# A change to a kernel

A Trainium2 kernel in raw Bass. Each change is traced through the code before it is run; then its result is given, and at the end why.

## The inputs

From the reference program:

~~~python
D_MODEL = 1024
BATCH = 1
SEQ = 512
DEPTH = 1
DEC_BATCH = 8
DEC_SEQ = 8
PAST_LEN = 4096
PAGE_SIZE = 128
N_BRANCH = 4
BR_WIDTH = D_MODEL // 2
SGU_GROUPS = 4
SGU_CHUNK = 128
SGU_GDIM = BR_WIDTH // SGU_GROUPS
LRU_HEADS = 4
LRU_HDIM = BR_WIDTH // LRU_HEADS
CONV_W = 4
LRU_C = 8.0
POOL_WINDOWS = (2, 4, 8, 16)
POOL_GROUPS = len(POOL_WINDOWS)
POOL_GDIM = BR_WIDTH // POOL_GROUPS
POOL_BUF = max(POOL_WINDOWS) - 1
HG_HEADS = 4
HG_DK = BR_WIDTH // HG_HEADS
HG_DV = BR_WIDTH // HG_HEADS
HG_CHUNK = 64
N_MEM = 256
X_HEADS = 4
X_HDIM = D_MODEL // X_HEADS
N_EXPERTS = 16
N_GROUPS = 4
EXPERTS_PER_GROUP = N_EXPERTS // N_GROUPS
TOP_K = 2
D_EXPERT = D_MODEL // 2
DN_ALPHA = (2 * DEPTH) ** 0.25
DN_BETA = (8 * DEPTH) ** -0.25
LN_EPS = 1e-5
RMS_EPS = 1e-6
SPLIT_POINTS = tuple(BR_WIDTH * k for k in range(1, 10))
IN_WIDTH = 9 * BR_WIDTH + N_BRANCH * D_MODEL
kernel_name = 'hybrid_gated_sgu_rglru_pool_hgrn2_moe_step'
~~~

The reference program's inputs, by name, type and shape:

~~~text
x_prompt: float32 [1, 512, 1024]
x_sample: float32 [8, 8, 1024]
mem_prompt: float32 [1, 256, 1024]
cache_mem_k: float32 [1, 8, 256, 4, 256]
cache_mem_v: float32 [1, 8, 256, 4, 256]
state_conv: float32 [1, 8, 3, 512]
state_rglru: float32 [1, 8, 512]
state_pool: float32 [1, 8, 15, 512]
state_hgrn: float32 [1, 8, 4, 128, 128]
ln_in_g: float32 [1024]
ln_in_b: float32 [1024]
w_in: float32 [1, 1024, 8704]
b_in: float32 [1, 8704]
sgu_ln_g: float32 [1, 512]
sgu_ln_b: float32 [1, 512]
sgu_w: float32 [1, 4, 128, 128]
sgu_b: float32 [1, 4, 128]
conv_w: float32 [1, 4, 512]
conv_b: float32 [1, 512]
lru_wr: float32 [1, 4, 128, 128]
lru_br: float32 [1, 512]
lru_wi: float32 [1, 4, 128, 128]
lru_bi: float32 [1, 512]
lru_lambda: float32 [1, 512]
pool_w: float32 [1, 4, 128, 128]
pool_b: float32 [1, 512]
pool_scale: float32 [1, 512]
hgrn_lb: float32 [1, 512]
hgrn_norm_g: float32 [1, 128]
w_branch: float32 [1, 4, 512, 1024]
w_out: float32 [1, 1024, 1024]
x_wq: float32 [1, 1024, 1024]
x_wk: float32 [1, 1024, 1024]
x_wv: float32 [1, 1024, 1024]
x_wo: float32 [1, 1024, 1024]
ln_g: float32 [1, 3, 1024]
ln_b: float32 [1, 3, 1024]
router_w: float32 [1024, 16]
router_b: float32 [16]
e_wg: float32 [1, 16, 1024, 512]
e_wu: float32 [1, 16, 1024, 512]
e_wd: float32 [1, 16, 512, 1024]
~~~

## The kernel

This version passes the check below. Parts that the changes do not touch are left out, as marked.

~~~python
from contextlib import ExitStack
import numpy as np
import concourse.bass as bass
from concourse import mybir
F32 = mybir.dt.float32
I32 = mybir.dt.int32
ALU = mybir.AluOpType
ACT = mybir.ActivationFunctionType
AX = mybir.AxisListType.X
D = 1024
W = 512
TP = 512
NSEQ, LSEQ = 8, 8
TS = NSEQ * LSEQ
T = TP + TS
P = 128
KD = D // P
KW = W // P
TILES = [P] * (TP // P) + [TS]
NT = len(TILES)
HALF = T // 2
PP = HALF * 2 - TP
PH = HALF - PP
# ... lines 24 to 72 left out
def psum_schedule():
    uses, count = {}, [0] * 8
    def add(name, bank):
        uses[name] = (bank, count[bank])
        count[bank] += 1
# ... lines 78 to 91 left out
    merge_base = None
    for step in mixer_steps():
        if step[0] == "merge":
            merge_base = merge_base or list(count)
# ... lines 96 to 135 left out
    return uses, merge_base, moe_base
# ... lines 137 to 139 left out
    return out
def mixer_steps():
    steps = [("z", "i", t, 0) for t in range(NT)]
    steps += [("z", g, h, n) for h in range(KW) for g in ("q", "f") for n in range(2)]
    rest = [("z", g, j, n) for g, j in z_units() for n in range(1 if g == "v" else 2)]
    own = [("hgrn", what, h) for h in range(KW) for what in ["prep", "keys", "state", "diag"]
           + [f"lev{n}" for n in range(len(LEVELS) + 2)] + ["out", "norm"]]
    while rest or own:
        if own:
            steps.append(own.pop(0))
        if rest:
            steps.append(rest.pop(0))
    units = [("merge", i, u) for i in range(PEEL) for u in range(16)]
    def merge(count):
        for _ in range(count):
# ... lines 155 to 173 stand in the diff
        steps.append(("sgu", "out", j))
    merge(len(units))
    steps.append(("states",))
    return steps
def step_units(step):
    if step[0] == "z":
        return [f"{step[1]}{step[2]}_{step[3]}"]
    if step[0] == "hgrn":
        what, h = step[1], step[2]
        if what == "keys":
            return [f"kdT{h}", f"kdS{h}"]
        if what == "state":
            return [f"U{h}", f"US{h}a", f"US{h}b"]
        if what == "diag":
            return [f"L{h}d", f"M{h}d"]
# ... lines 189 to 200 left out
    if step[1] != "product":
        return []
    return [f"{name}{step[2]}" for name in {"pool": ("pp", "ps"), "lru": ("rp", "ip", "rs"), "sgu": ("gp", "gs")}[step[0]]]
def weight_plan():
# ... lines 205 to 211 left out
    before = len(plan)
    plan += [(f"merge{i}_{k}", 1, f"mp{i}_{MERGE_LAST[k]}" if i < PEEL else None) for i in range(4) for k in range(6)]
# ... lines 214 to 217 left out
    for n, (name, dmas, last) in enumerate(plan):
        landed[n % RING] += 16 * dmas
        out.append((name, n % RING, landed[n % RING], last))
# ... lines 221 to 223 left out
def trunk(nc, x_p, x_s, mem, ck, cv, st_conv, st_h, st_pool, st_hg, ln_in_g, ln_in_b, w_in, b_in, sgu_g, sgu_b_ln,
# ... lines 225 to 227 left out
    uses, merge_base, moe_base = psum_schedule()
    steps = mixer_steps()
# ... lines 230 to 235 left out
    with ExitStack() as ctx:
        base = 16512
        def place(name, at, shape, dtype=F32):
            size = int(np.prod(shape[1:]))
            assert base + 4 * (at + size) <= 229344, name
            return nc.alloc_sbuf_tensor_at(name, shape, dtype, offset=base + 4 * at, align_bytes=4)
        def sem(name):
            return ctx.enter_context(nc.semaphore(name))
# ... lines 244 to 246 left out
        mer = place("mer", 26112, [P, KD, T])
        q_all = place("q_all", 26112, [P, KW, T])
        f_all = place("f_all", 28416, [P, KW, T])
        v_tok = place("v_tok", 30720, [P, NT, W])
        i_tok = place("i_tok", 33280, [P, NT, W])
        lng = place("lng", 35840, [P, D])
        lnb = place("lnb", 36864, [P, D])
        s_old = place("s_old", 35840, [P, NSEQ, P])
        s_new = place("s_new", 36864, [P, NSEQ, P])
        cst = place("cst", 37888, [P, C_N])
        pc = place("pc", 40520, [P, 120])
        wr = place("wr", 40640, [P, KW, P])
        wi = place("wi", 41152, [P, KW, P])
        wp = place("wp", 41664, [P, KW, P])
        swT = place("swT", 42176, [P, KW, P])
        sbT = place("sbT", 42688, [P, KW, TS])
        x_tok = place("x_tok", 42944, [P, NT, D])
        tmp = place("tmp", 42944, [P, 6, T])
# ... lines 265 to 270 stand in the diff
        bias_v = place("bias_v", 51628, [P, W])
        vm = place("vm", 52140, [P, 4, P])
        pst = place("pst", 52652, [P, KW, NSEQ * POOL_BUF])
        h0 = place("h0", 53132, [P, KW, NSEQ])
        mem_tok = place("mem_tok", 16896, [P, 2, D])
        memT = place("memT", 18944, [P, KD, NMEM])
        par = place("par", 20992, [P, P])
        raw_pool = place("raw_pool", 21120, [P, W])
        raw_conv = place("raw_conv", 21632, [P, W])
        raw_h = place("raw_h", 22144, [P, W])
        raw_sw = place("raw_sw", 22656, [P, KW, P])
        raw_sb = place("raw_sb", 23168, [P, KW, TS])
        k_stage = place("k_stage", 30720, [P, 2, D])
        v_stage = place("v_stage", 32768, [P, 2, D])
        small = place("small", 53164, [P, 44])
        st_out = place("st_out", 30720, [P, 3, W])
# ... lines 287 to 291 left out
        gate = place("gate", 33280, [P, 2, HALF])
        prod = place("prod", 33856, [P, 2, HALF])
# ... lines 294 to 328 left out
        bank = [ctx.enter_context(nc.psum_tensor(f"bank{b}", [P, 512], F32)) for b in range(8)]
        full = [sem(f"bank{b}_full") for b in range(8)]
        free = [sem(f"bank{b}_free") for b in range(8)]
        passed = sem("loop_wait_passed")
        landed = [sem(f"ring{k}_landed") for k in range(RING)]
        def acquire(eng, name):
            b, n = uses[name]
            if n:
                eng.wait_ge(free[b], n)
            return bank[b], full[b]
# ... lines 339 to 341 left out
        def plain_wait(eng, semaphore, value):
# ... lines 343 to 351 left out
        def arrived(eng, name):
            b, n = uses[name]
            eng.wait_ge(full[b], n + 1)
            return bank[b], free[b]
# ... lines 356 to 365 left out
        hg_vm, hg_sub, hg_exp, hg_x, hg_att, hg_rs, hg_done = (
# ... lines 367 to 373 left out
        v_normed, st_cols, sgu_done = sem("spatial_values_normed"), sem("state_columns"), sem("sgu_done")
        mer_add = sem("merge_added")
# ... lines 376 to 400 left out
        def _(sp):
            sp.dma_start(mem_tok[:], mem[0].rearrange("(m p) n -> p m n", p=P)).then_inc(mem_landed, 16)
            def slot_free(n):
                if n >= RING:
                    last = chunks[n - RING][3]
                    if last is None:
# ... lines 407 to 409 left out
                        sp.wait_ge(full[b], merge_base[b] + 8 * i + u // 2 + 1)
# ... lines 411 to 457 left out
            with sp.Fori(PEEL + 1, 4) as i:
                for k in range(6):
                    u = MERGE_LAST[k]
                    b = 2 + u % 2
                    loop_wait(sp, full[b], i * 8 + (merge_base[b] - 8 + u // 2 + 1))
# ... lines 463 to 498 left out
        def _(act):
            seen = [0]
            def link(ins):
                seen[0] += 1
                ins.then_inc(act_step, 1)
                act.wait_ge(act_step, seen[0])
# ... lines 505 to 534 left out
            def z_out(step):
                _, g, j, half = step
# ... lines 537 to 547 left out
                at = half * HALF
                if g == "xb":
                    if half == 0:
                        act.activation(xpad[:, j, 3:3 + HALF], ps[:, 0:HALF], fn, bias=b).then_inc(fr, 1)
                    else:
                        act.activation(xpad[:, j, 3 + HALF:3 + TP], ps[:, 0:PH], fn, bias=b)
                        dst = xpad[:, j, 3 + TP:].rearrange("p (b t) -> p b t", b=NSEQ)[:, :, 3:]
                        act.activation(dst, ps[:, PH:HALF].rearrange("p (b t) -> p b t", b=NSEQ), fn, bias=b).then_inc(fr, 1)
# ... lines 556 to 558 left out
                act.activation(dst[:, at:at + HALF], ps[:, 0:HALF], fn, bias=b).then_inc(fr, 1)
            def hgrn(what, h):
                if what == "prep":
                    if h:
                        act.wait_ge(hg_done, h)
# ... lines 564 to 566 left out
                    for half in range(2):
                        released(act, f"f{h}_{half}")
                    act.activation(tmp[:, 3], f, ACT.Sigmoid, scale=-1.0)
                    link(act.activation(tmp[:, 1], f, ACT.Abs))
                    link(act.activation(tmp[:, 1], tmp[:, 1], ACT.Exp, scale=-1.0))
                    act.activation(tmp[:, 4], tmp[:, 1], ACT.Ln, bias=small[:, 33:34]).then_inc(hg_ln, 1)
                elif what == "keys":
                    act.wait_ge(hg_b, h + 1)
                    act.activation(tmp[:, 1], tmp[:, 0], ACT.Exp).then_inc(hg_e, 1)
                    act.wait_ge(hg_d, h + 1)
                    act.activation(tmp[:, 4], tmp[:, 4], ACT.Exp).then_inc(hg_k, 1)
                    copy_out(f"kdT{h}", kdT[:, 0:4, :], (0, 512))
                    copy_out(f"kdS{h}", kdT[0:TS, 4, :], (0, P), TS)
                elif what.startswith("lev") and int(what[3:]) < len(LEVELS):
# ... lines 581 to 583 left out
                    e = tmp[:, 1 if int(what[3:]) % 2 == 0 else 4, 0:size]
                    act.activation(e, e, ACT.Exp).then_inc(hg_exp, 1)
                elif what == "out":
                    for name, a, b in ((f"OP{h}", 0, TP), (f"OS{h}", TP, T)):
                        ps, fr = arrived(act, name)
                        act.activation(tmp[:, 1, a:b], ps[:, 0:b - a], ACT.Copy)
                        act.activation(tmp[:, 4, a:b], ps[:, 0:b - a], ACT.Square).then_inc(fr, 1)
                elif what == "norm":
                    for name, a, b in ((f"SP{h}", 0, TP), (f"SS{h}", TP, T)):
                        ps, fr = arrived(act, name)
                        act.activation(tmp[:, 4, a:b], ps[:, 0:b - a], ACT.Ln, bias=small[:, 32:33],
                                       scale=1.0 / P).then_inc(fr, 1)
                    released(act, f"SP{h}")
                    released(act, f"SS{h}")
                    act.activation(tmp[:, 4], tmp[:, 4], ACT.Exp, scale=-0.5).then_inc(hg_rs, 1)
            def released(eng, name):
                b, n = uses[name]
                eng.wait_ge(free[b], n + 1)
            def lru(what, j):
# ... lines 603 to 610 stand in the diff
                    act.wait_ge(lr_u, 1)
                    act.activation(small[:, 20:24], small[:, 8:12], ACT.Ln).then_inc(lr_l, 1)
                for name, row, dst in ((f"rp{j}", PAR_BR, 1), (f"ip{j}", PAR_BI, 2)):
                    ps, fr = arrived(act, name)
                    act.activation(tmp[:, dst, 0:TP], ps[:, :], ACT.Sigmoid, bias=pc[:, row + j:row + j + 1]).then_inc(fr, 1)
                ps, fr = arrived(act, f"rs{j}")
                act.activation(tmp[:, 1, TP:T], ps[:, 0:TS], ACT.Sigmoid, bias=pc[:, PAR_BR + j:PAR_BR + j + 1])
                act.activation(tmp[:, 2, TP:T], ps[:, TS:2 * TS], ACT.Sigmoid,
                               bias=pc[:, PAR_BI + j:PAR_BI + j + 1]).then_inc(fr, 1)
                for name in (f"rp{j}", f"ip{j}", f"rs{j}"):
                    released(act, name)
                act.wait_ge(lr_c0, 2)
                link(act.activation(tmp[:, 3], tmp[:, 1], ACT.Exp, scale=pc[:, 109 + j:110 + j]))
                act.activation(tmp[:, 1], tmp[:, 1], ACT.Tanh, scale=pc[:, 113 + j:114 + j]).then_inc(lr_a, 1)
            def merge_unit(wait, i, u):
                d = (u // 4) * 2 + (u % 4) // 2
                b = u % 2
                wait(act, full[b], i * 8 + (merge_base[b] + u // 2 + 1))
                wait(act, free[2 + b], i * 8 + (merge_base[2 + b] + u // 2))
                col = i * (-8) + (PAR_BIN + GZ * KW + 8 * 3 + d)
                act.activation(gate[:, b, :], bank[b][:, 0:HALF], ACT.Sigmoid,
                               bias=pc[:, bass.ds(col, 1)]).then_inc(free[b], 1)
            for step in steps:
                if step[0] == "z":
                    z_out(step)
                elif step[0] == "hgrn":
                    hgrn(step[1], step[2])
                elif step[0] == "lru":
                    lru(step[1], step[2])
                elif step[0] == "merge":
                    if step == ("merge", 0, 0):
                        act.wait_ge(hg_done, KW)
                    merge_unit(plain_wait, step[1], step[2])
                elif step == ("sgu", "norm", 0):
# ... lines 645 to 647 left out
                elif step[0] == "states":
                    for k, (name, rows) in enumerate((("oc", 36), ("op", 120), ("oq", 15))):
                        copy_out(name, st_out[0:rows, k, :], (0, 512), rows)
            with act.Fori(PEEL, 4) as i:
                for u in range(16):
                    merge_unit(loop_wait, i, u)
# ... lines 654 to 660 left out
            for c in range(4):
                for n in range(4):
                    copy_out(f"q{c}{n}", qT[:, 2 * c + n // 2, (n % 2) * HALF:(n % 2) * HALF + HALF], (0, HALF))
# ... lines 664 to 691 left out
            def turn_rows(n_expr, u):
                loop_wait(act, full[2], n_expr + (moe_base[2] + 1))
                act.activation(xgT[:, u, 0:4, :], bank[2][:, :].rearrange("p (a b) -> p a b", a=4), ACT.Copy).then_inc(free[2], 1)
            act.wait_ge(full[2], moe_base[2] + 1)
            act.activation(xgT[:, 0, 0:4, :], bank[2][:, :].rearrange("p (a b) -> p a b", a=4), ACT.Copy).then_inc(free[2], 1)
# ... lines 697 to 699 left out
            with act.Fori(0, MOE_T // 2) as i:
                for u in range(2):
                    with act.If(i * 2 + u < used):
                        n = i * 2 + u
                        loop_wait(act, full[0], i * 2 + (moe_base[0] + u + 1))
                        act.activation(hs[:, u, :], bank[0][:, :], ACT.Silu).then_inc(free[0], 1)
                        turn_rows(i * 2 + (u + 1), 1 - u)
                        loop_wait(act, full[4], i * 2 + (moe_base[4] + u + 1))
                        act.activation(hT[:, u], bank[4][:, :].rearrange("p (a b) -> p a b", a=4), ACT.Copy).then_inc(free[4], 1)
                        loop_wait(act, full[5], i * 2 + (moe_base[5] + u + 1))
                        loop_wait(act, ys_stored[u], i * 16 + 16)
                        act.activation(y_out[:, u, 0:512], bank[5][:, :], ACT.Copy).then_inc(free[5], 1)
                        loop_wait(act, free[5], i * 2 + (moe_base[5] + u + 1))
                        loop_wait(act, free[6], i * 2 + (moe_base[6] + u + 1))
# ... lines 714 to 719 left out
        def _(pe):
# ... lines 721 to 723 left out
            def released(name):
                b, n = uses[name]
                pe.wait_ge(free[b], n + 1)
# ... lines 727 to 788 left out
            def z_mm(step):
                _, g, j, half = step
# ... lines 791 to 804 left out
                for k in range(KD):
                    m = mm(ps[:, 0:HALF], slot_k8(slot)[:, k, at:at + P], xT[:, k, half * HALF:half * HALF + HALF],
                           k == 0, k == KD - 1)
                m.then_inc(fu, 1)
            def hgrn(what, h):
                hc = slice(P * h, P * h + P)
                if what == "keys":
                    pe.wait_ge(hg_kd, h + 1)
                    ps, fu = acquire(pe, f"kdT{h}")
                    for c in range(4):
                        m = pe.transpose(ps[:, P * c:P * c + P], tmp[:, 4, P * c:P * c + P], ident)
                    m.then_inc(fu, 1)
                    ps, fu = acquire(pe, f"kdS{h}")
                    pe.transpose(ps[0:TS, 0:P], tmp[:, 4, TP:T], ident).then_inc(fu, 1)
                elif what == "state":
# ... lines 820 to 832 left out
                elif what == "diag":
                    pe.wait_ge(hg_ln, h + 1)
                    for half in range(2):
                        released(f"q{h}_{half}")
                    level(f"L{h}d", f"M{h}d", tmp[:, 3], q_all[:, h])
                elif what.startswith("lev"):
                    n = int(what[3:]) - 1
                    if 0 <= n < len(LEVELS):
                        pe.wait_ge(hg_x, len(LEVELS) * h + n + 1)
                        x = tmp[:, 2 if n % 2 == 0 else 5]
                        level(f"L{h}{n}", f"M{h}{n}" if LEVELS[n] <= 4 else None, x, x)
                elif what == "out":
# ... lines 845 to 861 left out
                elif what == "norm":
# ... lines 863 to 866 left out
                    mm(ps[:, :], ones, tmp[:, 4, 0:TP], True, True).then_inc(fu, 1)
                    ps, fu = acquire(pe, f"SS{h}")
                    mm(ps[:, 0:TS], ones, tmp[:, 4, TP:T], True, True).then_inc(fu, 1)
# ... lines 870 to 882 left out
            def merge_unit(wait, i, u):
                d, half, gk, pk = (u // 4) * 2 + (u % 4) // 2, u % 2, (1, 2, 4, 5)[u // 4], (0, 3)[u // 8]
                for k in (gk, pk):
                    s = (first_merge + k) % RING
                    wait(pe, landed[s], i * 16 + (chunk[f"merge0_{k}"][1]))
                wait(pe, free[half], i * 8 + (merge_base[half] + u // 2))
                g_w = slot_k8((first_merge + gk) % RING)
                for k in range(KD):
                    m = mm(bank[half][:, 0:HALF], g_w[:, k, P * (d % 2):P * (d % 2) + P],
                           xT[:, k, half * HALF:half * HALF + HALF], k == 0, k == KD - 1)
                m.then_inc(full[half], 1)
                wait(pe, free[2 + half], i * 8 + (merge_base[2 + half] + u // 2))
                p_w = slot_k4((first_merge + pk) % RING)
                for k in range(KW):
                    rhs = ob[:, bass.ds(3 - i, 1), k, half * HALF:half * HALF + HALF].rearrange("p a n -> p (a n)")
                    m = mm(bank[2 + half][:, 0:HALF], p_w[:, k, P * (d % 4):P * (d % 4) + P], rhs, k == 0, k == KW - 1)
                m.then_inc(full[2 + half], 1)
            for step in steps:
                if step[0] == "z":
                    z_mm(step)
                elif step[0] == "hgrn":
                    hgrn(step[1], step[2])
                elif step[0] == "merge":
                    if step[2] == 0:
                        if step[1] == 0:
                            pe.wait_ge(hg_done, KW)
                        else:
                            for j in range(KW):
                                released(f"pp{j}")
                                released(f"ps{j}")
                    merge_unit(plain_wait, step[1], step[2])
                elif step[0] != "states" and step[1] != "product":
                    pass
                elif step[0] == "pool":
                    j = step[2]
                    pe.wait_ge(ld_small, 16 * SMALL_LOADS)
                    pe.wait_ge(pl_d, j + 1)
                    both(wp[:, j, :], ob[:, 2, j], (f"pp{j}", f"ps{j}"))
# ... lines 921 to 927 stand in the diff
                    mm(ps[:, :], wi[:, j, :], x[:, 0:TP], True, True).then_inc(fu, 1)
                    ps, fu = acquire(pe, f"rs{j}")
                    mm(ps[:, 0:TS], wr[:, j, :], x[:, TP:T], True, True)
                    mm(ps[:, TS:2 * TS], wi[:, j, :], x[:, TP:T], True, True).then_inc(fu, 1)
                elif step[0] == "sgu":
                    j = step[2]
                    pe.wait_ge(v_normed, NT + 2)
                    ps, fu = acquire(pe, f"gp{j}")
                    for c in range(4):
                        m = mm(ps[:, P * c:P * c + P], v_tok[:, c, P * j:P * j + P], swT[:, j, :], True, True)
                    m.then_inc(fu, 1)
                    ps, fu = acquire(pe, f"gs{j}")
                    mm(ps[:, 0:TS], v_tok[0:TS, 4, P * j:P * j + P], sbT[0:TS, j, :], True, True).then_inc(fu, 1)
                elif step[0] == "states":
                    pe.wait_ge(st_cols, KW * 2)
                    for name, src, rows in (("oc", lambda j: att_m[:, 36 * j:36 * j + 36], 36),
                                            ("op", lambda j: att[:, 135 * j + 15:135 * j + 135], 120),
                                            ("oq", lambda j: att[:, 135 * j:135 * j + 15], 15)):
                        ps, fu = acquire(pe, name)
                        for j in range(KW):
                            m = pe.transpose(ps[0:rows, P * j:P * j + P], src(j), ident)
                        m.then_inc(fu, 1)
            pe.wait_ge(sgu_done, KW)
            with pe.Fori(PEEL, 4) as i:
                for u in range(16):
                    merge_unit(loop_wait, i, u)
            def token_major(name, x, w, t):
                rows = TILES[t]
                for s in range(2):
                    ps, fu = acquire(pe, f"{name}{t}{'ab'[s]}")
                    for c in range(2):
                        slot = arrived_chunk(f"{w}{2 * s + c}")
                        for k in range(KD):
# ... lines 961 to 967 stand in the diff
                turn_tokens("yT", x_tok, t, ln_out, NT + t + 1)
            for t in range(NT):
                released(f"yT{t}a")
                released(f"yT{t}b")
            for c in range(4):
                slot = arrived_chunk(f"wq{c}")
                for n in range(4):
                    ps, fu = acquire(pe, f"q{c}{n}")
                    for k in range(KD):
                        m = mm(ps[:, 0:HALF], slot_k8(slot)[:, k, P * (n // 2):P * (n // 2) + P],
                               xT[:, k, (n % 2) * HALF:(n % 2) * HALF + HALF], k == 0, k == KD - 1)
                    m.then_inc(fu, 1)
            k_use, v_use = [0, 0], [0, 0]
            def turn_keys(item):
                if item == ITEMS or not attention_item(item)[3]:
# ... lines 983 to 1073 left out
            def turn_gathered(u):
                for s in range(2):
                    for e in range(4):
                        c = 4 * s + e
                        m = pe.transpose(bank[2 + s][:, P * e:P * e + P], xg[:, u, P * c:P * c + P], ident)
                    m.then_inc(full[2 + s], 1)
            pe.wait_ge(xg_landed[0], 16)
            pe.wait_ge(free[2], moe_base[2])
            pe.wait_ge(free[3], moe_base[3])
            turn_gathered(0)
            used = tiles_used(pe)
            with pe.Fori(0, MOE_T // 2) as i:
                for u in range(2):
                    with pe.If(i * 2 + u < used):
                        loop_wait(pe, free[2], i * 2 + (moe_base[2] + u + 1))
                        loop_wait(pe, free[3], i * 2 + (moe_base[3] + u + 1))
                        for g in range(2):
                            loop_wait(pe, free[g], i * 2 + (moe_base[g] + u))
                            for c in range(2):
# ... lines 1093 to 1095 left out
                                for k in range(KD):
                                    m = mm(bank[g][:, 256 * c:256 * c + 256], xgT[:, u, k, :], w[:, k, :], k == 0, k == KD - 1)
# ... lines 1098 to 1100 left out
                        loop_wait(pe, free[1], i * 2 + (moe_base[1] + u + 1))
                        loop_wait(pe, free[4], i * 2 + (moe_base[4] + u))
                        for e in range(4):
                            m = pe.transpose(bank[4][:, P * e:P * e + P], hs[:, u, P * e:P * e + P], ident)
                        m.then_inc(full[4], 1)
                        loop_wait(pe, free[4], i * 2 + (moe_base[4] + u + 1))
                        for s in range(2):
                            k6 = 6 * u + 4 + s
                            loop_wait(pe, free[5 + s], i * 2 + (moe_base[5 + s] + u))
                            loop_wait(pe, mlanded[k6], i * 16 + (moe_landed[k6] + 16))
                            w = mring[:, k6, :].rearrange("p (k n) -> p k n", k=KW)
                            for k in range(KW):
                                m = mm(bank[5 + s][:, :], hT[:, u, k, :], w[:, k, :], k == 0, k == KW - 1)
                            m.then_inc(full[5 + s], 1)
        @block.vector
        def _(dve):
            seen = [0]
            def link(ins):
                seen[0] += 1
                ins.then_inc(dve_step, 1)
                dve.wait_ge(dve_step, seen[0])
            def released(name):
                b, n = uses[name]
                dve.wait_ge(free[b], n + 1)
# ... lines 1125 to 1144 left out
            def norm_tiles(get, g, b, done, before=None):
                first = n_ln[0]
                for t in range(NT + 1):
# ... lines 1148 to 1151 left out
                    if t:
                        norm_apply(first + t - 1, get(t - 1), g, b, TILES[t - 1], done)
# ... lines 1154 to 1158 left out
            def hgrn(what, h):
                b, e1, x2, kk, e4, x5 = (tmp[:, n] for n in range(6))
# ... lines 1161 to 1168 left out
                elif what == "keys":
# ... lines 1170 to 1175 left out
                    for half in range(2):
                        released(f"q{h}_{half}")
# ... lines 1178 to 1182 left out
                elif what == "state":
# ... lines 1184 to 1210 left out
                elif what == "diag":
# ... lines 1212 to 1217 left out
                elif what.startswith("lev"):
# ... lines 1219 to 1244 left out
                    if n >= 2:
                        l = n - 2
                        parts = [(f"L{h}{l}", 0, TP, (4, P), P)]
                        if LEVELS[l] <= 4:
                            parts.append((f"M{h}{l}", TP, T, (1, TS), TS))
# ... lines 1250 to 1262 left out
                elif what == "norm":
                    dve.wait_ge(hg_rs, h + 1)
                    for half in range(2):
                        released(f"go{h}_{half}")
                    link(dve.scalar_tensor_tensor(e1, e1, pc[:, PAR_NG:PAR_NG + 1], e4, ALU.mult, ALU.mult))
                    o = ob[:, 3, h, :]
                    dve.tensor_tensor(o, o, e1, ALU.mult).then_inc(hg_done, 1)
            LP, LS = POOL_BUF + TP, POOL_BUF + LSEQ
            def pool(what, j):
# ... lines 1272 to 1278 left out
                if what != "window":
# ... lines 1280 to 1284 left out
                    lo = 2 * h - 1
                    dst = csum[:, n % 2, :]
                    link(dve.tensor_tensor(dst[:, lo:], src[:, lo:], src[:, lo - h:LP + NSEQ * LS - h], ALU.add))
                    src = dst
                def prompt(t):
                    return t[:, POOL_BUF:LP]
                def samples(t):
                    return t[:, LP:].rearrange("p (b t) -> p b t", b=NSEQ)[:, :, POOL_BUF:]
                w = 1.0 / WINDOWS[j]
                link(dve.scalar_tensor_tensor(o[:, 0:TP], prompt(src), w, prompt(c), ALU.mult, ALU.subtract))
                dve.scalar_tensor_tensor(o[:, TP:T].rearrange("p (b t) -> p b t", b=NSEQ), samples(src), w, samples(c),
                                         ALU.mult, ALU.subtract)
                link(dve.tensor_tensor(small[:, 0:16], src[:, POOL_BUF:POOL_BUF + 16],
                                       cst[:, C_RC + 16 * j:C_RC + 16 * j + 16], ALU.mult))
                link(dve.tensor_tensor(o[:, 0:16], small[:, 0:16], c[:, POOL_BUF:POOL_BUF + 16], ALU.subtract))
                dve.tensor_copy(att[:, 135 * j:135 * j + 15], c[:, LP - 15:LP]).then_inc(st_cols, 1)
# ... lines 1301 to 1307 stand in the diff
                    dve.tensor_tensor(small[:, 0:4], small[:, 28:32], lam, ALU.max).then_inc(lr_c0, 1)
                    dve.wait_ge(lr_y, 1)
                    dve.tensor_scalar(small[:, 8:12], small[:, 4:8], 1.0, None, ALU.add).then_inc(lr_u, 1)
                    dve.wait_ge(lr_u, 1)
                    link(dve.tensor_scalar(small[:, 12:16], small[:, 8:12], -1.0, None, ALU.add))
                    link(dve.tensor_scalar(small[:, 16:20], small[:, 12:16], 0.0, None, ALU.is_equal))
                    link(dve.tensor_tensor(small[:, 12:16], small[:, 12:16], small[:, 16:20], ALU.add))
                    link(dve.reciprocal(small[:, 12:16], small[:, 12:16]))
                    dve.wait_ge(lr_l, 1)
                    link(dve.tensor_tensor(small[:, 20:24], small[:, 20:24], small[:, 16:20], ALU.add))
                    link(dve.tensor_tensor(small[:, 20:24], small[:, 20:24], small[:, 4:8], ALU.mult))
                    link(dve.tensor_tensor(small[:, 20:24], small[:, 20:24], small[:, 12:16], ALU.mult))
                    link(dve.scalar_tensor_tensor(small[:, 20:24], small[:, 28:32], 0.0, small[:, 20:24], ALU.max, ALU.add))
                    dve.tensor_scalar(pc[:, 109:113], small[:, 20:24], -LRU_C, None, ALU.mult)
                    dve.tensor_scalar(pc[:, 113:117], small[:, 20:24], LRU_C, None, ALU.mult).then_inc(lr_c0, 1)
                xs = xpad[:, j, 3 + TP:].rearrange("p (b t) -> p b t", b=NSEQ)
                for half in range(2):
                    released(f"xb{j}_{half}")
                released("cst")
                dve.wait_ge(zeroed, 4)
                dve.wait_ge(pl_d, KW)
                xo = x[:, TP:T].rearrange("p (b t) -> p b t", b=NSEQ)
                def cw(k):
                    return pc[:, PAR_CW + KW * k + j:PAR_CW + KW * k + j + 1]
                cb = pc[:, PAR_CB + j:PAR_CB + j + 1]
                dve.tensor_scalar(x[:, 0:TP], xpad[:, j, 0:TP], cw(0), cb, ALU.mult, ALU.add)
                link(dve.tensor_scalar(xo, xs[:, :, 0:LSEQ], cw(0), cb, ALU.mult, ALU.add))
                for k in range(1, CONV_W):
                    dve.scalar_tensor_tensor(x[:, 0:TP], xpad[:, j, k:k + TP], cw(k), x[:, 0:TP], ALU.mult, ALU.add)
                    ins = dve.scalar_tensor_tensor(xo, xs[:, :, k:k + LSEQ], cw(k), xo, ALU.mult, ALU.add)
                    if k < CONV_W - 1:
                        link(ins)
                ins.then_inc(lr_xc, 1)
                dve.tensor_copy(att_m[:, 36 * j:36 * j + 3], xpad[:, j, TP:TP + 3])
# ... lines 1342 to 1356 stand in the diff
                dve.tensor_tensor(g[:, TP:T:LSEQ], g[:, TP:T:LSEQ], small[:, 0:8], ALU.add)
                link(dve.tensor_tensor(a, a, cst[:, C_RL:C_RL + T], ALU.mult))
                link(dve.tensor_tensor_scan(hh, a, g, 0.0, ALU.mult, ALU.add))
                dve.tensor_copy(att_m[:, 36 * j + 27:36 * j + 28], hh[:, TP - 1:TP])
                dve.tensor_copy(att_m[:, 36 * j + 28:36 * j + 36], hh[:, TP + LSEQ - 1:T:LSEQ]).then_inc(st_cols, 1)
                for half in range(2):
                    released(f"yg{j}_{half}")
                o = ob[:, 1, j]
                link(dve.tensor_tensor(o, o, hh, ALU.mult))
            def sgu(what, j):
                if what == "norm":
                    dve.wait_ge(biased, 2 * NT)
                    dve.wait_ge(ld_rows, 32 + 48)
                    norm_tiles(lambda t: v_tok[0:TILES[t], t, :], sg_g, sg_b, v_normed)
                    released("sgw")
                    released("wbd")
                    dve.tensor_tensor(swT[:], swT[:], cview(C_TRI, P, (KW, P)), ALU.mult).then_inc(v_normed, 1)
                    dve.tensor_tensor(sbT[0:TS], sbT[0:TS], cview(C_TRI, TS, (KW, TS)), ALU.mult).then_inc(v_normed, 1)
                if what != "out":
                    return
                t0 = tmp[:, 0]
                row = sgu_rows[:, P * j:P * j + P]
                ps, fr = arrived(dve, f"gp{j}")
                dve.tensor_tensor(t0[:, 0:TP].rearrange("p (a c) -> p a c", c=P),
                                  ps[:, :].rearrange("p (a c) -> p a c", c=P),
                                  row.unsqueeze(1).to_broadcast([P, 4, P]), ALU.add).then_inc(fr, 1)
                ps, fr = arrived(dve, f"gs{j}")
                dve.tensor_tensor(t0[:, TP:T].rearrange("p (a c) -> p a c", c=LSEQ),
                                  ps[:, 0:TS].rearrange("p (a c) -> p a c", c=LSEQ),
                                  row[:, 0:LSEQ].unsqueeze(1).to_broadcast([P, NSEQ, LSEQ]), ALU.add).then_inc(fr, 1)
                released(f"gp{j}")
                released(f"gs{j}")
                for half in range(2):
# ... lines 1390 to 1404 stand in the diff
                    hgrn(step[1], step[2])
# ... lines 1406 to 1413 stand in the diff
            with dve.Fori(PEEL, 4) as i:
                for u in range(16):
                    merge_unit(loop_wait, i, u)
            def freed(name, ins):
                b, n = uses[name]
                ins.then_inc(free[b], 1)
                dve.wait_ge(free[b], n + 1)
            def residual(name, t):
                rows = TILES[t]
                for s in range(2):
                    ps, _ = arrived(dve, f"{name}{t}{'ab'[s]}")
                    x = x_tok[0:rows, t, 512 * s:512 * s + 512]
                    freed(f"{name}{t}{'ab'[s]}", dve.scalar_tensor_tensor(x, x, ALPHA, ps[0:rows, :], ALU.mult, ALU.add))
            def tile_of(t):
                return x_tok[0:TILES[t], t, :]
            dve.wait_ge(ld_x, 32 * NT)
# ... lines 1430 to 1467 left out
            names = ("score", "select", "first", "second", "scratch", "chosen", "weight", "combine", "slot", "equal")
# ... lines 1469 to 1482 left out
            sel, fst, snd = by(arr["select"], 4), by(arr["first"], 4), by(arr["second"], 4)
# ... lines 1484 to 1486 left out
            link(dve.scalar_tensor_tensor(arr["scratch"], arr["first"], -1e30, arr["select"], ALU.mult, ALU.add))
# ... lines 1488 to 1492 left out
            link(dve.tensor_tensor(arr["chosen"], arr["first"], arr["second"], ALU.add))
# ... lines 1494 to 1556 left out
            dve.tensor_copy(xgT[:, 0, 4:8, :], bank[3][:, :].rearrange("p (a b) -> p a b", a=4)).then_inc(free[3], 1)
            used = tiles_used(dve)
            with dve.Fori(0, MOE_T // 2) as i:
                for u in range(2):
                    with dve.If(i * 2 + u < used):
                        loop_wait(dve, full[1], i * 2 + (moe_base[1] + u + 1))
                        loop_wait(dve, free[0], i * 2 + (moe_base[0] + u + 1))
                        dve.tensor_tensor(hs[:, u, :], hs[:, u, :], bank[1][:, :], ALU.mult).then_inc(free[1], 1)
                        loop_wait(dve, full[3], i * 2 + (moe_base[3] + u + 2))
                        dve.tensor_copy(xgT[:, 1 - u, 4:8, :], bank[3][:, :].rearrange("p (a b) -> p a b", a=4)).then_inc(free[3], 1)
                        loop_wait(dve, full[6], i * 2 + (moe_base[6] + u + 1))
                        loop_wait(dve, ys_stored[u], i * 16 + 16)
                        dve.tensor_copy(y_out[:, u, 512:1024], bank[6][:, :]).then_inc(free[6], 1)
# ... lines 1570 to 1583 left out
        def _(pool):
# ... lines 1585 to 1620 left out
            for (st, out, k) in ((k_stage, o_mk, 3), (v_stage, o_mv, 7)):
                for c in range(k - 3, k + 1):
                    b, n = uses[f"kv{c}"]
                    pool.wait_ge(free[b], n + 1)
                pool.dma_start(out[0, 0].rearrange("(m p) h d -> p m (h d)", p=P), st[:]).then_inc(kv_stored, 16)
            def released(name):
                b, n = uses[name]
                pool.wait_ge(free[b], n + 1)
            def add_bias(buf, rows, name):
                pool.wait_ge(ld_bias, 32)
                for t in range(NT):
                    released(f"{name}{t}_0")
                    v = buf[0:TILES[t], t, :]
                    pool.tensor_tensor(v, v, rows[0:TILES[t]], ALU.add).then_inc(biased, 1)
            add_bias(i_tok, bias_i, "i")
            for h in range(KW):
                if h:
                    b, n = uses[f"OS{h - 1}"]
                    pool.wait_ge(full[b], n + 1)
                else:
                    pool.wait_ge(ln_out, NT)
                pool.dma_start(s_old[:], st_hg[0, :, h].rearrange("b k v -> k b v")).then_inc(s0_landed, 16)
                released(f"U{h}")
                pool.dma_start(o_hg_p[0, 0, h], s_pr[:, 3, :]).then_inc(hg_stored, 16)
                released(f"US{h}a")
# ... lines 1646 to 1652 stand in the diff
                    pool.memset(cpad[:, j, 0:POOL_BUF], 0.0)
                else:
                    pool.wait_ge(pl_d, j - 1)
                for half in range(2):
                    released(f"c{j}_{half}")
                released("pst")
                c = cpad[:, j % 2]
                cs = c[:, LP:].rearrange("p (b t) -> p b t", b=NSEQ)
                pool.tensor_copy(c[:, POOL_BUF:LP], ob[:, 2, j, 0:TP])
                pool.tensor_copy(cs[:, :, 0:POOL_BUF], pst[:, j, :].rearrange("p (b t) -> p b t", b=NSEQ))
                pool.tensor_copy(cs[:, :, POOL_BUF:], ob[:, 2, j, TP:T].rearrange("p (b t) -> p b t", b=NSEQ)).then_inc(pl_pad, 1)
            add_bias(v_tok, bias_v, "v")
            pool.wait_ge(hg_stored, 32 * KW)
            pool.wait_ge(biased, 2 * NT)
            load_rows(sg_g[:], sgu_g[0])
            load_rows(sg_b[:], sgu_b_ln[0])
# ... lines 1669 to 1671 left out
            for name in ("oc", "op", "oq"):
                released(name)
            outs = ((o_conv_p[0, 0], st_out[0:3, 0, :]), (o_conv_s[0].rearrange("b t c -> (b t) c"), st_out[3:27, 0, :]),
                    (o_h_p[0], st_out[27:28, 0, :]), (o_h_s[0], st_out[28:36, 0, :]),
                    (o_pool_s[0].rearrange("b t c -> (b t) c"), st_out[0:120, 1, :]), (o_pool_p[0, 0], st_out[0:15, 2, :]))
            for dst, src in outs:
                pool.dma_start(dst, src).then_inc(out_stored, 16)
            pool.wait_ge(sgu_done, KW)
            pool.wait_ge(v_normed, NT + 2)
            for t in range(NT):
                pool.dma_start(x_tok[0:TILES[t], t, :], x0_d[P * t:P * t + TILES[t], :]).then_inc(ld_x, 16)
            load_rows(lng[:], ln_g[0, 0])
            load_rows(lnb[:], ln_b[0, 0])
            pool.wait_ge(ld_x, 32 * NT)
            spare = MOE_T - MOE_MIN
            pool.dma_start(ys_d[MOE_MIN * P:].rearrange("(t p) n -> p t n", p=P),
# ... lines 1688 to 1694 stand in the diff
                item = loads[n]
                kset = attention_item(item)[2]
                if n >= 2:
                    before = loads[n - 2] if n > 2 else 3
                    b, use = uses[f"O{before}b" if values else f"KT{loads[n - 2]}_3"]
                    pool.wait_ge(full[b], use + 1)
                prompt, samples = ((o_mk, ck), (o_mv, cv))[values]
                src = prompt[0, 0] if item == 0 else samples[0, item - 4]
                dst, landed_kv = ((kv_k, k_landed), (kv_v, v_landed))[values]
                pool.dma_start(dst[kset][:], src.rearrange("(m p) h d -> p m (h d)", p=P)).then_inc(landed_kv[kset], 16)
            load_memory(0, 0)
            for n in range(len(loads)):
                if n + 1 < len(loads):
                    load_memory(n + 1, 0)
                load_memory(n, 1)
                if n == 1:
# ... lines 1711 to 1762 left out
def kernel(**inputs):
# ... lines 1764 to 1771 left out
    for name, a in named:
        arrays[f"in_{name}_dram"] = a
        args.append(nc.dram_tensor(f"in_{name}_dram", a.shape, _mybir.dt.from_np(a.dtype), kind="ExternalInput").ap())
    for i, shape in enumerate(_OUTS):
        args.append(nc.dram_tensor(f"out_{i}_dram", shape, _mybir.dt.float32, kind="ExternalOutput").ap())
# ... lines 1777 to 1779 left out
~~~

## The check

Each version is built for the chip and then run in the instruction-level simulator with its race detector on. The run must end, and the outputs must be finite and agree with the reference within bounds. A version can fail by a data race, a semaphore race, a deadlock, NaN or inf, wrong values, a read of memory that it has not written, or a refusal by the build. The simulator fills memory that was never written with NaN and refuses most reads of bytes that still belong to an earlier tile. The race detector takes semaphore waits and drains, with what follows from them, as order. Queue order serves between TensorE's matmuls and transposes, except in the row-tile case below; on another engine it does not order a compute instruction's write after an earlier compute instruction's read, whatever the distance. It also counts as data races, when nothing orders them, two engines on one PSUM bank and 32-partition quadrant, reads included; two matmuls from different row tiles of one tiling mode into one bank and quadrant; and two Pool instructions in which different Q7 cores both read or both write the same 16 partitions, the cores being counted from each operand's start partition. A wait on an engine's compute instruction covers its earlier compute instructions. Most reads of SBUF or PSUM bytes last written under another tensor's name are refused, padding included.

## Change 1, to the kernel above

~~~diff
--- before.py
+++ after.py
@@ -155,19 +155,29 @@
             if units:
                 steps.append(units.pop(0))
     for j in range(KW):
-        steps += [("pool", "window", j), ("pool", "product", j)]
+        steps.append(("pool", "window", j))
+        merge(1)
+        steps.append(("pool", "product", j))
         merge(1)
         steps.append(("pool", "out", j))
+    steps.append(("lru", "conv", 0))
+    merge(1)
+    steps += [("lru", "product", 0), ("lru", "sigmoids", 0)]
+    for j in range(KW):
         merge(1)
-    for j in range(KW):
-        steps += [("lru", "conv", j), ("lru", "product", j)]
-        merge(2)
         steps.append(("lru", "gate", j))
-        merge(2)
+        merge(1)
+        if j < KW - 1:
+            steps.append(("lru", "conv", j + 1))
+            merge(1)
+            steps.append(("lru", "product", j + 1))
+            merge(1)
         steps.append(("lru", "scan", j))
+        if j < KW - 1:
+            steps.append(("lru", "sigmoids", j + 1))
         merge(1)
     steps.append(("sgu", "norm", 0))
-    merge(1)
+    merge(2)
     for j in range(KW):
         steps.append(("sgu", "product", j))
         merge(1)
@@ -265,6 +275,7 @@
         att = place("att", 46400, [P, T])
         att_m = place("att_m", 46976, [P, T])
         kdT = place("kdT", 47552, [P, 5, P])
+        conv_out = [tmp[:, 0], place("conv_odd", 47552, [P, T])[:]]
         s_pr = place("s_pr", 48192, [P, 4, P])
         xpad = place("xpad", 48704, [P, KW, 3 + TP + NSEQ * (3 + LSEQ)])
         bias_i = place("bias_i", 51116, [P, W])
@@ -603,8 +614,10 @@
                 if what == "scan":
                     act.wait_ge(lr_m, j + 1)
                     act.activation(tmp[:, 1], tmp[:, 1], ACT.Sqrt).then_inc(lr_s, 1)
-                if what != "product":
+                if what != "sigmoids":
                     return
+                if j:
+                    act.wait_ge(st_cols, KW + j)
                 if j == 0:
                     act.wait_ge(lr_c0, 1)
                     act.activation(small[:, 4:8], small[:, 0:4], ACT.Exp, scale=-1.0).then_inc(lr_y, 1)
@@ -921,7 +934,7 @@
                 elif step[0] == "lru":
                     j = step[2]
                     pe.wait_ge(lr_xc, j + 1)
-                    x = tmp[:, 0]
+                    x = conv_out[j % 2]
                     ps, fu = acquire(pe, f"rp{j}")
                     mm(ps[:, :], wr[:, j, :], x[:, 0:TP], True, True).then_inc(fu, 1)
                     ps, fu = acquire(pe, f"ip{j}")
@@ -961,7 +974,7 @@
                             m = mm(ps[0:rows, 256 * c:256 * c + 256], x[:, k, P * t:P * t + rows], slot_k8(slot)[:, k, :],
                                    k == 0, k == KD - 1)
                     m.then_inc(fu, 1)
-            pe.wait_ge(mer_add, 1 + 4 * 16)
+            pe.wait_ge(mer_add, 3 * 16)
             for t in range(NT):
                 token_major("mix", mer, "wo", t)
             for t in range(NT):
@@ -1301,7 +1314,7 @@
                 dve.tensor_copy(att[:, 135 * j + 15:135 * j + 135].rearrange("p (b t) -> p b t", b=NSEQ),
                                 c[:, LP:].rearrange("p (b t) -> p b t", b=NSEQ)[:, :, LSEQ:]).then_inc(pl_d, 1)
             def lru_conv(j):
-                x = tmp[:, 0]
+                x = conv_out[j % 2]
                 if j == 0:
                     lam = pc[:, PAR_LAM:PAR_LAM + 4]
                     link(dve.tensor_scalar(small[:, 28:32], lam, -1.0, None, ALU.mult))
@@ -1342,15 +1355,15 @@
                 dve.tensor_copy(att_m[:, 36 * j + 3:36 * j + 27].rearrange("p (b t) -> p b t", b=NSEQ),
                                 xs[:, :, LSEQ:LSEQ + 3])
             def lru_gate(j):
-                x, r, g, a, u, hh = (tmp[:, n] for n in range(6))
+                r, g, a, u, hh = (tmp[:, n] for n in range(1, 6))
                 dve.wait_ge(lr_xc, j + 1)
                 dve.wait_ge(lr_a, j + 1)
-                link(dve.tensor_tensor(g, g, x, ALU.mult))
+                link(dve.tensor_tensor(g, g, conv_out[j % 2], ALU.mult))
                 link(dve.tensor_scalar(u, r, 1.0, None, ALU.add))
                 link(dve.reciprocal(u, u))
                 dve.scalar_tensor_tensor(r, r, 2.0, u, ALU.mult, ALU.mult).then_inc(lr_m, 1)
             def lru_scan(j):
-                x, r, g, a, u, hh = (tmp[:, n] for n in range(6))
+                r, g, a, u, hh = (tmp[:, n] for n in range(1, 6))
                 dve.wait_ge(lr_s, j + 1)
                 link(dve.tensor_tensor(g, g, r, ALU.mult))
                 link(dve.tensor_tensor(small[:, 0:8], a[:, TP:T:LSEQ], h0[:, j, :], ALU.mult))
@@ -1390,15 +1403,20 @@
                     released(f"u{j}_{half}")
                 dve.tensor_tensor(ob[:, 0, j], ob[:, 0, j], t0, ALU.mult).then_inc(sgu_done, 1)
                 dve.wait_ge(sgu_done, j + 1)
-            def merge_unit(wait, i, u):
+            def merge_unit(wait, i, u, first=False, second=False):
                 d, half = (u // 4) * 2 + (u % 4) // 2, u % 2
                 nb = 2 + half
                 wait(dve, full[nb], i * 8 + (merge_base[nb] + u // 2 + 1))
                 wait(dve, free[half], i * 8 + (merge_base[half] + u // 2 + 1))
-                wait(dve, mer_add, i * 16 + (u + 1))
+                o = mer[:, d, half * HALF:half * HALF + HALF]
+                if first:
+                    dve.tensor_tensor(o, gate[:, half, :], bank[nb][:, 0:HALF], ALU.mult).then_inc(free[nb], 1)
+                    wait(dve, free[nb], i * 8 + (merge_base[nb] + u // 2 + 1))
+                    return
+                if not (second and u == 0):
+                    wait(dve, mer_add, (i - 1) * 16 + u)
                 dve.tensor_tensor(prod[:, half, :], gate[:, half, :], bank[nb][:, 0:HALF], ALU.mult).then_inc(free[nb], 1)
                 wait(dve, free[nb], i * 8 + (merge_base[nb] + u // 2 + 1))
-                o = mer[:, d, half * HALF:half * HALF + HALF]
                 dve.tensor_tensor(o, o, prod[:, half, :], ALU.add).then_inc(mer_add, 1)
             for step in steps:
                 if step[0] == "hgrn":
@@ -1406,8 +1424,10 @@
                 elif step[0] == "pool":
                     pool(step[1], step[2])
                 elif step[0] == "merge":
-                    merge_unit(plain_wait, step[1], step[2])
-                elif step[0] == "lru" and step[1] != "product":
+                    if step == ("merge", 0, 0):
+                        dve.wait_ge(hg_done, KW)
+                    merge_unit(plain_wait, step[1], step[2], step[1] == 0, step[1] == 1)
+                elif step[0] == "lru" and step[1] in ("conv", "gate", "scan"):
                     {"conv": lru_conv, "gate": lru_gate, "scan": lru_scan}[step[1]](step[2])
                 elif step[0] == "sgu":
                     sgu(step[1], step[2])
@@ -1646,7 +1666,6 @@
                 released(f"US{h}b")
                 pool.dma_start(o_hg_s[0, :, h].rearrange("b k v -> k b v"), s_new[:]).then_inc(hg_stored, 16)
             pool.wait_ge(hg_done, KW)
-            pool.memset(mer[:], 0.0).then_inc(mer_add, 1)
             LP, LS = POOL_BUF + TP, POOL_BUF + LSEQ
             for j in range(KW):
                 if j < 2:
@@ -1688,7 +1707,7 @@
                            x_tok[:, 0:1, :].to_broadcast([P, spare, D])).then_inc(rows_filled, 16)
             pool.dma_start(rw[:], rt_w.rearrange("(k p) e -> p k e", p=P)).then_inc(rt_landed, 16)
             pool.wait_ge(kv_stored, 32)
-            pool.wait_ge(mer_add, 1 + 4 * 16)
+            pool.wait_ge(mer_add, 3 * 16)
             pool.wait_ge(out_stored, 16 * 7)
             loads = [0] + list(range(4, ITEMS))
             def load_memory(n, values):
~~~

### Trace

1. The diff, hunk by hunk.
- `mixer_steps`: merges are respaced; lru conv and product j+1 now come before scan j; a "sigmoids" step appears.
- `conv_odd`: [P, 576] at 47552, the same start as `kdT`.
- ACT lru: the body runs on "sigmoids", with a new wait on `st_cols`.
- PE lru: the operand becomes `conv_out[j % 2]`.
- PE and Pool: the `mer_add` target becomes 48.
- DVE conv, gate, scan: the conv buffer alternates.
- DVE `merge_unit`: i = 0 writes `mer` directly, and counts of `mer_add` shift.
- DVE step loop: a `hg_done` wait and two flags.
- Pool: the memset of `mer` goes.

2. The unit order, by hand. The pool phase emits units 0 to 7. Conv 0 is followed by unit 8, product 0 and sigmoids 0. For j=0: 9, gate 0, 10, conv 1, 11, product 1, 12, scan 0, sigmoids 1, 13. For j=1: 14, gate 1, 15, conv 2, 16, product 2, 17, scan 1, sigmoids 2, 18. For j=3: 24, gate 3, 25, scan 3, 26. Then norm, 27 and 28, then the sgu units. The value of `PEEL` is not printed; PE's branch for `step[1]` above 0 fits 2. Unit 16 is then (1, 0), where PE waits for every `pp` and `ps` release; pool out 3 is far earlier on every engine, so that wait cannot close a cycle.

3. Does the first merge, now ahead of pool product 0, upset the PSUM counts? `merge_base` is a copy of `count` at the first merge, and pp0 now follows it. Products 1 to 3 already followed it before the change and must have kept off banks 0 to 3 for `merge_base[b] + u // 2` to hold. The bank choice itself is in left-out lines, but it is computed from the same step list that the engines walk. The printed lines show no contradiction.

4. Space and names for `conv_odd`. It covers 47552 to 48128, and `s_pr` starts at 48192, so it stays inside `kdT`'s 640 words. DVE conv 1 writes 0:512 and then the 64 sample columns under the new name before PE or DVE reads them. `kdT`'s readers are PE hgrn matmuls whose results lead to `hg_done`, which DVE waits for at ("merge", 0, 0). The places of `cpad`, `csum` and the sgu rows are not printed. Conv 0's `dve.wait_ge(pl_d, KW)` ends the window work in any case; whether a row buffer lies on those bytes cannot be judged.

5. Can conv 2 overwrite `tmp[:, 0]` while product 0 reads it? Gate 0 on DVE waits `lr_a` at 1. ACT increments that after arrivals of rp0, ip0 and rs0, which cover all four matmuls. Gate 0's own read carries `link`. Conv 2 follows gate 1, so both readers are done. Conv 3 over `conv_odd` has the same shape: gate 1 waits `lr_a` at 2.

6. Can sigmoids 1 overwrite `tmp[:, 1..3]` that scan 0 still uses? ACT waits `st_cols` at KW + 1 = 5. The four pool windows give 4 increments; scan 0's last `att_m` copy gives the fifth. That copy follows the linked `tensor_tensor_scan` of a and g, and the linked product with r. So reads and writes of r, g and a are complete. For j=3 the target is 7, met by scan 2. All increments come from DVE in its own order, and no wait can be met by a different one. The total stays 8 for PE's states step.

7. A cycle from that wait? ACT issues Sqrt 0 with `lr_s`, then blocks on `st_cols` 5. DVE scan 0 needs `lr_s` 1 and `yg0` releases only, both earlier on ACT. Product 1 on PE needs `lr_xc` 2 from conv 1, before scan 0, and banks that sigmoids 0 and earlier steps freed. Unit 12's sigmoid precedes Sqrt 0 on ACT and precedes scan 0 on DVE. DVE gate 1 waits `lr_a` 2 from sigmoids 1, which precedes units 13 and 14 on ACT. The order is the same list on every engine.

8. `mer` without the memset. For i=0 and u=0..15, `d` runs 0 to 7 with both halves, so all 8 × 576 columns are written under the name `mer`. The bytes alias `q_all` and `f_all`. The removed Pool memset waited only on `hg_done`; DVE now waits on `hg_done` at 4 before unit 0. ACT's reads of f lead to `hg_ln`, and PE's reads of q lead to level results that DVE consumed on the way to norm. `gate` is written by ACT before DVE reads it, through `free[half]`.

9. The counts. Unit (1, 0) skips the `mer_add` wait. Its reads of `mer` are covered by the i=0 waits `wait(dve, free[nb], ...)`, each on the instruction that wrote `mer`. Unit (1, 1) waits 0 + 1 = 1, unit (1, 15) waits 15, loop unit (2, 0) waits 16, and (3, 15) waits 47. Each is the previous add, which also protects `prod` two units back. Total increments are 3 × 16 = 48, matching PE and Pool.

10. Does the loop accept `(i - 1) * 16 + u`? The kernel already builds `3 - i` and `i * (-8)`, and for i from 2 the value is positive. `loop_wait` itself is left out. The direct multiply has one PSUM input and an SBUF output, which is legal for VectorE; the Trainium skill's PSUM page allows at most one tensor input from PSUM there.

11. Gate overwriting at i=0: ACT waits `free[2 + b]` at `u // 2`, incremented by the DVE multiply that reads `gate`, so unit u+2 cannot write early. The Trainium skill's PSUM page also counts two engines on one bank and quadrant as a collision; DVE's wait for `full[nb]` and PE's for `free[2 + half]` keep them apart.

12. Weighing. After scan 3, sgu writes `tmp[:, 0]`; its last PE reader, product 2, is closed by `lr_a` 3. The riskiest new access is ACT's sigmoid of j+1 into `tmp[:, 1]` straight after scan j, closed by `act.wait_ge(st_cols, KW + j)`. What remains open is in left-out lines: buffers sharing 47552, and any other `mer_add` waiter. The forecast is a pass.

Verdict before the run: it passes the check (chance of passing: 85 in 100).

### Result

The version passed the check.

## Why change 1 passed

A near version deadlocked:

~~~text
DeadlockException: Deadlock detected!
simulate(): machine quiescent with 41 timeline(s) still parked — deadlock:
  core 0 I-220: parked on SemWait { wait: SyncWait { sync_type: semaphore, id: 103, ant_name: Some("bank3_full"), wait_mode: sem_ge_imm, wait_value: Some(26), wait_reg: None }, receive_overhead_ns: 0 }
  core 0 I-3334: parked on SemWait { wait: SyncWait { sync_type: semaphore, id: 108, ant_name: Some("bank0_free"), wait_mode: sem_ge_imm, wait_value: Some(26), wait_reg: None }, receive_overhead_ns: 29 }
[cut]
~~~

From that version to this one:

~~~diff
--- before.py
+++ after.py
@@ -163,5 +163,5 @@
     steps.append(("lru", "conv", 0))
     merge(1)
-    steps.append(("lru", "product", 0))
+    steps += [("lru", "product", 0), ("lru", "sigmoids", 0)]
     for j in range(KW):
         merge(1)
@@ -174,4 +174,6 @@
             merge(1)
         steps.append(("lru", "scan", j))
+        if j < KW - 1:
+            steps.append(("lru", "sigmoids", j + 1))
         merge(1)
     steps.append(("sgu", "norm", 0))
@@ -613,5 +615,5 @@
                     act.wait_ge(lr_m, j + 1)
                     act.activation(tmp[:, 1], tmp[:, 1], ACT.Sqrt).then_inc(lr_s, 1)
-                if what != "product":
+                if what != "sigmoids":
                     return
                 if j:
@@ -1426,5 +1428,5 @@
                         dve.wait_ge(hg_done, KW)
                     merge_unit(plain_wait, step[1], step[2], step[1] == 0, step[1] == 1)
-                elif step[0] == "lru" and step[1] != "product":
+                elif step[0] == "lru" and step[1] in ("conv", "gate", "scan"):
                     {"conv": lru_conv, "gate": lru_gate, "scan": lru_scan}[step[1]](step[2])
                 elif step[0] == "sgu":
~~~

The easiest place to break is ACT's sigmoids for j+1. They refill `tmp[:, 1]` to `tmp[:, 3]`, which scan j still uses, so ACT first runs `act.wait_ge(st_cols, KW + j)`, where the line's `j` is the sigmoids' own index, one above that of the scan. The increment that meets it comes from DVE's `lru_scan(j)`, and that scan first needs `lr_s`, which ACT's own scan j step raises. The code's rule: an in-order engine must not wait for something that needs its own later instruction. Here `("lru", "sigmoids", j + 1)` is appended after `("lru", "scan", j)`, so ACT has issued the square root before it blocks.

The near version ran the same body at the product step, behind the guard `if what != "product":`. Product 1 stands before unit 12 and scan 0. ACT waits there for `st_cols` at 5 while only the four pool increments exist. The fifth needs scan 0 on DVE, which needs ACT's unit 12 and Sqrt 0, both behind the blocked wait. The parked wait on `bank0_free` for 26 is likely a follower: both DVE's unit 12 and PE's unit 14 need ACT's unit 12 to free bank 0. The message names neither engine, and the cut part may hold the `st_cols` wait.

PE's product 1 keeps its early place, since it needs only `lr_xc` and free banks.

On a chip. No chip run of this version is shown, and a pass in the simulator leaves that open.

The trace in hindsight. The forecast was right. Step 7 decided it: Sqrt 0 is issued before ACT blocks on `st_cols` 5, and unit 12 precedes both. Step 6 gives the count of that wait, 4 + 1. The `KW + j` that step 12 quotes counts the sigmoids' own j, as step 6 does. Step 2's `PEEL` of 2 was a guess from PE's branch, step 3 rested on the left-out bank choice, step 4 on unprinted places, and step 10 on the unprinted `loop_wait`. The result does not show the value of `PEEL`; it settles the others for the simulator: no sharing of 47552 and no other `mer_add` waiter broke the run.

To carry over. When software pipelining moves the next iteration's work ahead of this iteration's tail, check each wait added for buffer reuse: the instruction that meets it must not depend on something the waiting engine issues later.
